# A change to a kernel

A Trainium2 kernel in raw Bass. Each change is traced through the code before it is run; then its result is given, and at the end why.

## The inputs

From the reference program:

~~~python
D_MODEL = 2048
BATCH = 1
SEQ = 256
DEPTH = 1
HEAD_DIM = 128
N_GDN_HEADS = 8
N_MOBA_HEADS = 8
GDN_WIDTH = N_GDN_HEADS * HEAD_DIM
MOBA_WIDTH = N_MOBA_HEADS * HEAD_DIM
MIX_WIDTH = GDN_WIDTH + MOBA_WIDTH
IN_PROJ_WIDTH = 4 * GDN_WIDTH + 2 * N_GDN_HEADS + 3 * MOBA_WIDTH
GDN_CONV = 4
GDN_CHUNK = 64
MOBA_BLOCK = 256
MOBA_TOPK = 3
MOBA_Q_CHUNK = 64
REL_BUCKETS = 32
REL_MAX_DIST = 128
MEM_LEN = 256
N_XATTN_HEADS = 4
XATTN_WIDTH = N_XATTN_HEADS * HEAD_DIM
D_FF = 5632
FFN_CONV = 3
EPS = 1e-6
NEG = -1e30
DEPTH_2 = 2
N_A_LAYERS = max(DEPTH_2 // 2, 1)
N_B_LAYERS = DEPTH_2 - N_A_LAYERS
SSM_EXPAND = 2
D_INNER = SSM_EXPAND * D_MODEL
SSM_HEAD_DIM = 64
SSM_HEADS = D_INNER // SSM_HEAD_DIM
SSM_GROUPS = 8
D_STATE = 128
D_CONV = 4
CHUNK = 128
GN = SSM_GROUPS * D_STATE
CONV_DIM = D_INNER + 2 * GN
D_IN_PROJ = D_INNER + CONV_DIM + SSM_HEADS
ATT_HEAD_DIM = 64
ATT_HEADS = D_MODEL // ATT_HEAD_DIM
KV_HEADS = 4
Q_PER_KV = ATT_HEADS // KV_HEADS
WINDOW = 128
def setup_inputs(seed=0):
    out = dict(first_inputs(seed))
    for name, value in second_inputs(seed + 1).items():
        if name != "x":
            out[name + "_2"] = value
    return out
def setup_inputs(seed=0):
    import zlib
    import numpy as np
    out = dict(_drawn_inputs(seed))
    spreads = {}
    factors = {'gdn_norm_g': 7.437,
     'moba_norm_g': 4.18,
     'xattn_norm_g': 8.0,
     'mem_norm_g': 8.0,
     'ffn_norm_g': 4.477,
     'ffn_conv_b': 6.281,
     'a_conv_b_2': 6.036,
     'a_d_2': 2.733,
     'a_norm_w_2': 64.003,
     'kv_b_2': 8.0,
     'b_q_bias_2': 194.851,
     'b_sinks_2': 36.624}
    for name, (base, spread) in spreads.items():
        noise = np.random.default_rng([zlib.crc32(name.encode()), seed]).standard_normal(out[name].shape)
        drawn = base * np.exp(spread * noise) if base else spread * noise
        out[name] = __import__('jax').numpy.asarray(drawn.astype(out[name].dtype))
    for name, factor in factors.items():
        out[name] = (out[name] * factor).astype(out[name].dtype)
    return out
~~~

## The kernel

This version passes the check below. Parts that the changes do not touch are left out, as marked.

~~~python
import math
from collections import deque
from contextlib import ExitStack
import concourse.bass as bass
from concourse import mybir
import numpy as np
F32 = mybir.dt.float32
F32R = mybir.dt.float32r
I32 = mybir.dt.int32
ACT = mybir.ActivationFunctionType
ALU = mybir.AluOpType
AX = mybir.AxisListType
STOP = 99
GAPS = (1, 1, 1, 2, 2)
P = 128
S = 256
NEG = -1e30
CK = 8
RAW = 5
HL = 4
AHEAD = 3
ALPHA = 4.0 ** 0.25
PARAMS = [
    ("mix_g", 16), ("xattn_g", 16), ("mem_g", 16), ("ffn_g", 16), ("final_g", 16),
    ("ln_g", 32), ("ln_b", 32), ("gdn_cw", 96), ("gdn_g", 1), ("moba_g", 1),
    ("ffn_cw", 132), ("ffn_cb", 44), ("a_cw", 192), ("a_cb", 48), ("a_nw", 32), ("a_d", 32),
    ("kv_b", 4), ("q_b", 16), ("a_log", 8), ("dt_b", 8), ("dtb2", 1), ("alog2", 1), ("sinks", 32),
]
CONSTS = [
    ("ident", 128), ("U", 128), ("L", 128), ("lev", 7 * 128), ("ones", 128),
    ("caus", 128), ("prev", 128), ("caus2", 128), ("rot", 128), ("invf", 1), ("onehot", 384), ("mhalf", 16),
]
def offsets(table):
    at, out = 0, {}
    for name, n in table:
        out[name] = (at, at + n)
        at += n
    return out, at
POFF, PN = offsets(PARAMS)
COFF, CN = offsets(CONSTS)
def constants():
    i = np.arange(P)
    c = np.zeros((P, CN), np.float32)
    def put(name, v):
        c[:v.shape[0], COFF[name][0]:COFF[name][0] + v.shape[1]] = v
# ... lines 46 to 53 left out
    put("lev", np.concatenate(lev, 1) * 1.0)
    put("ones", np.ones((P, P)))
    put("mhalf", np.full((P, 16), -0.5))
    causal = np.where(i[None, :] <= i[:, None], 0.0, NEG)
# ... lines 58 to 80 left out
    def matmul(self, *a, **k):
        return lambda e: e.matmul(*a, **k)
    def transpose(self, *a, **k):
        return lambda e: e.transpose(*a, **k)
    def activation(self, *a, **k):
        return lambda e: e.activation(*a, **k)
    def tensor_tensor(self, *a, **k):
        return lambda e: e.tensor_tensor(*a, **k)
    def tensor_scalar(self, *a, **k):
        return lambda e: e.tensor_scalar(*a, **k)
    def scalar_tensor_tensor(self, *a, **k):
        return lambda e: e.scalar_tensor_tensor(*a, **k)
    def tensor_copy(self, *a, **k):
        return lambda e: e.tensor_copy(*a, **k)
    def tensor_reduce(self, *a, **k):
        return lambda e: e.tensor_reduce(*a, **k)
    def reciprocal(self, *a, **k):
        return lambda e: e.reciprocal(*a, **k)
    def memset(self, *a, **k):
        return lambda e: e.memset(*a, **k)
    def dma_start(self, *a, **k):
        return lambda e: e.dma_start(*a, **k)
LATER = Later()
class Engine:
    def __init__(self, sem):
        self.sem, self.n, self.ops, self.seen = sem, 0, [], {}
    def __call__(self, fn, *after, inc=True):
# ... lines 108 to 110 left out
        while stack:
            t = stack.pop()
            if t is None:
                continue
            if isinstance(t, list):
# ... lines 116 to 122 left out
        self.n += inc
        self.ops.append((waits, fn and fn(LATER), inc))
        return (self.sem, self.n) if inc else None
class DmaSem:
    def __init__(self, sem):
        self.sem, self.n = sem, 0
    def next(self):
        self.n += 16
        return (self.sem, self.n)
class Buf:
    def __init__(self, ap):
        self.ap, self.w = ap, []
class Pool:
    def __init__(self, name, aps):
        self.name, self.free, self.least = name, deque(Buf(a) for a in aps), len(aps)
    def get(self):
        if not self.free:
            raise RuntimeError(f"no free place in {self.name}")
        self.least = min(self.least, len(self.free) - 1)
        return self.free.popleft()
    def put(self, b, *toks):
        b.w = list(toks)
        self.free.append(b)
def program(nc, d, out, order):
# ... lines 147 to 149 left out
    def sem(name):
        if name not in sems:
            sems[name] = len(sems)
        return sems[name]
    mem = {}
    def sb(name, shape, dt=F32):
        t = ctx.enter_context(nc.sbuf_tensor(name, shape, dt))
        mem[name] = t
        return t
    V, A, G, T, D = (Engine(sem(n)) for n in ("s_dve", "s_act", "s_pool", "s_pe", "s_sp"))
    def bc(ap, n):
        return ap.unsqueeze(2).broadcast_to([ap.shape[0], ap.shape[1], n])
    def rep(ap, n):
        return ap.unsqueeze(1).broadcast_to([ap.shape[0], n, ap.shape[1]])
    XT = sb("XT", [P, 16, S])
    XH = sb("XH", [P, 16, S], F32R)
    XL = sb("XL", [P, 16, S], F32R)
    WR = sb("WR", [P, RAW, CK * P])
    WH = sb("WH", [P, HL, CK * P], F32R)
    WL = sb("WL", [P, HL, CK * P], F32R)
    par = sb("par", [P, PN])
    con = sb("con", [P, CN])
    OH = sb("OH", [P, 16, S], F32R)
    OL = sb("OL", [P, 16, S], F32R)
    KM = sb("KM", [P, 4, S])
    VM = sb("VM", [P, 4, 2, P])
    RB = sb("RB", [P, S])
    ACC = sb("ACC", [P, S])
# ... lines 178 to 184 left out
    with nc.sbuf_tensor("OX", [P, 12, S], F32R) as OX:
        pass
    t2x = sb("t2x", [P, 6, 512])
    def pc(name, i=0, n=1):
        return par[:, POFF[name][0] + i:POFF[name][0] + i + n]
    def cc(name, i=0, n=P, p=P):
        return con[0:p, COFF[name][0] + i:COFF[name][0] + i + n]
    ident, U, L, ones = cc("ident"), cc("U"), cc("L"), cc("ones")
    banks = [ctx.enter_context(nc.psum_tensor(f"b{i}", [P, 512], F32)) for i in range(8)]
    PB = Pool("big banks", [b[:, :] for b in banks[0:3]])
    PS = Pool("small banks", [b[:, :] for b in banks[3:8]])
    T2 = Pool("T2", [t2s[:, i, :] for i in range(12)]
              + [t2x[:, i, :] for i in range(6)])
    borrowed = list(T2.free)[12:]
    T1 = Pool("T1", [t1s[:, i, :] for i in range(10)])
    CV = Pool("CV", [cvs[:, i, :] for i in range(3)])
    SM = Pool("SM", [sms[:, i, :] for i in range(24)])
    OS = [Buf((OH[:, i, :], OL[:, i, :])) for i in range(16)]
    OS += [Buf((OX[:, 2 * i, :], OX[:, 2 * i + 1, :])) for i in range(6)]
    s_par = DmaSem(sem("s_par"))
    def load(dst, src, s, *after):
        t = s.next()
        D(lambda e: (e.dma_start(dst, src), 16, t[0]), *after, inc=False)
        return t
    load(par[:, :], d["params"], s_par)
    PAR = (s_par.sem, 16)
# ... lines 211 to 215 left out
    def chunk_src(key):
        name, m, k0, k1, nm = key
        if nm == 1:
            return d[name][m, :, k0:k1, :].rearrange("p k c -> p (k c)"), (k1 - k0) * P
        return d[name][m:m + nm, :, :, :].rearrange("m p k c -> p m (k c)"), nm * (k1 - k0) * P
    def issue(i):
        src, n = chunk_src(order[i])
        s = i % RAW
        dst = WR[:, s, 0:n]
        if order[i][4] > 1:
            dst = dst.rearrange("p (m x) -> p m x", m=order[i][4])
        raw_tok[i] = load(dst, src, raw_sem[s], raw_free[s])
    def split(i):
        n = chunk_src(order[i])[1]
        r, s = i % RAW, i % HL
        w, h, l = WR[:, r, 0:n], WH[:, s, 0:n], WL[:, s, 0:n]
        th = A(lambda e: e.activation(h, w, ACT.Copy), raw_tok[i], hl_free[s])
        tl = V(lambda e: e.tensor_tensor(l, w, h.bitcast(F32), ALU.subtract), raw_tok[i], hl_free[s], th)
        raw_free[r] = [th, tl]
        split_tok[i] = [th, tl]
    def pump(upto):
        while state["split"] < min(upto, len(order)):
            while state["issued"] < min(state["split"] + RAW, len(order)):
                issue(state["issued"])
                state["issued"] += 1
            split(state["split"])
            state["split"] += 1
            while state["issued"] < min(state["split"] + RAW, len(order)):
                issue(state["issued"])
                state["issued"] += 1
    def use(key):
        i = state["used"]
        state["used"] += 1
        seq.append(key)
        if order is not None:
            assert order[i] == key
            pump(i + AHEAD + (not late[0]))
        return i, WH[:, i % HL, :], WL[:, i % HL, :], split_tok.get(i)
    late = [True]
    def more(i):
        if order is not None and late[0]:
            pump(i + 1 + AHEAD)
    def used(i, t):
        hl_free[i % HL] = [t]
# ... lines 260 to 281 left out
    def begin(g, gap=1, first=1):
        small.append((g, gap, turn[0] + first))
    def drain(left=0):
        while evacs or len(small) > left:
            slot()
    def product(name, m, xs, kt, evac, M=P, nm=1, kparts=None):
        bank = PB.get()
        ps = bank.ap[0:M, 0:S]
        if kparts is None:
            kparts = [(k, min(k + CK, kt)) for k in range(0, kt, CK)]
        t = None
        for k0, k1 in kparts:
            i, h, l, st = use((name, m, k0, k1, 1))
            for k in range(k0, k1):
# ... lines 296 to 301 left out
                t = T(lambda e, a=wl, b=xh, g=g: e.matmul(ps, a, b, start=False, stop=g),
                      inc=(k == k1 - 1))
                if k == k0 + 3 and k < k1 - 1:
                    slot()
                    more(i)
# ... lines 307 to 320 left out
                T(lambda e, p=ps, a=wh, b=xh, f=(k == 0): e.matmul(p, a, b, start=f, stop=False),
                  st, xt, bank.w, inc=False)
                T(lambda e, p=ps, a=wh, b=xl: e.matmul(p, a, b, start=False, stop=False), inc=False)
                t = T(lambda e, p=ps, a=wl, b=xh, g=(k == kt - 1): e.matmul(p, a, b, start=False, stop=g),
                      inc=(k == kt - 1))
            PB.put(bank, *evac(m + j, ps, t))
        used(i, t)
        slot()
    xtok = [None] * 16
    x_last = [None]
    def xs(k):
        return XH[:, k, :], XL[:, k, :], xtok[k]
    def split_x(k, src, g, t):
        th = A(lambda e: e.activation(XH[:, k, :], src, ACT.Copy, scale=g), t, x_last[0], PAR)
        tl = V(lambda e: e.scalar_tensor_tensor(XL[:, k, :], src, g, XH[:, k, :].bitcast(F32),
                                                ALU.mult, ALU.subtract), th, x_last[0], t, PAR)
        xtok[k] = [th, tl]
        return [th, tl]
    acc = {"t": None, "r": []}
    def add_square(k, src, t, E=None):
        b = T1.get()
        if E is G:
            ta = G(lambda e: e.tensor_tensor(b.ap, src, src, ALU.mult), t, b.w)
        else:
            ta = A(lambda e: e.activation(b.ap, src, ACT.Square), t, b.w)
        if k == 0:
            acc["t"] = G(lambda e: e.tensor_copy(ACC[:, :], b.ap), ta, acc["r"])
        else:
            acc["t"] = G(lambda e: e.tensor_tensor(ACC[:, :], ACC[:, :], b.ap, ALU.add), ta, acc["t"])
        T1.put(b, acc["t"])
        return ta
    def rsq(ps_ap, n, scale, eps, post, tps):
        b, c = SM.get(), SM.get()
        t1 = V(lambda e: e.tensor_scalar(b.ap[:, 0:n], ps_ap, scale, eps, ALU.mult, ALU.add), tps, b.w)
        t3 = G(lambda e: e.tensor_tensor(c.ap[:, 0:n], b.ap[:, 0:n], cc("mhalf", 0, n), ALU.pow), t1, c.w)
        SM.put(b, t3)
        if post != 1.0:
            t3 = G(lambda e: e.tensor_scalar(c.ap[:, 0:n], c.ap[:, 0:n], post, None, ALU.mult), t3)
        return c, t3, t1
    def rows(cols, n, tcols, bank, M=P, rhs=None):
        t = None
        for u in range(n):
            t = T(lambda e, u=u: e.matmul(bank.ap[0:M, u * P:(u + 1) * P],
                                          cols[:, u:u + 1].broadcast_to([P, M]),
                                          ident if rhs is None else rhs, start=True, stop=True),
                  tcols, bank.w, PAR, inc=(u == n - 1))
        return t
    def token_scale(scale, eps, post, dst, tdst):
        bank = PS.get()
        for c in range(2):
            t = T(lambda e, c=c: e.matmul(bank.ap[:, c:c + 1], ACC[:, c * P:(c + 1) * P], ones[:, 0:1],
                                          start=True, stop=True), acc["t"], bank.w, inc=(c == 1))
        acc["r"] = [t]
        b, tb, tr = rsq(bank.ap[:, 0:2], 2, scale, eps, post, t)
        PS.put(bank, tr)
        yield
        bank = PS.get()
        t = rows(b.ap, 2, tb, bank)
        SM.put(b, t)
        tw = V(lambda e: e.tensor_copy(dst, bank.ap[:, 0:S]), t, tdst)
        PS.put(bank, tw)
        return tw
    def transpose4(srcs, toks, bank, Kp=P):
        for i, s in enumerate(srcs):
            t = T(lambda e, i=i, s=s: e.transpose(bank.ap[:, i * P:i * P + s.shape[0]], s,
                                                  cc("ident", 0, s.shape[0], s.shape[0])),
                  toks, bank.w, PAR, inc=(i == len(srcs) - 1))
        return t
    if order is not None:
        issue(0)
        state["issued"] = 1
    s_x = [DmaSem(sem(f"s_x{i}")) for i in range(4)]
    XLD = [load(XT[:, 4 * i:4 * i + 4, :], d["xT"][:, 4 * i:4 * i + 4, :], s_x[i]) for i in range(4)]
    rb_free = []
    x_use = []
    RT = None
    s_con = DmaSem(sem("s_con"))
    while order is not None and state["issued"] < 3:
        issue(state["issued"])
        state["issued"] += 1
    load(con[:, :], d["consts"], s_con)
    load(relp[:, :], d["rel"], s_con)
    CON = load(posb[:, :], d["positions"], s_con)
    def norm_steps(eps=1e-6):
        nonlocal RT
        RT = yield from token_scale(1.0 / 2048, eps, 1.0, RB[:, :], rb_free)
    def start_norm():
        begin(norm_steps(), 1, 2)
    for k in range(16):
        if order is not None and k % 5 == 0:
            split(k // 5) if k < 15 else None
            state["split"] = min(k // 5 + 1, 3)
# ... lines 413 to 416 left out
    V(None, CON, inc=False)
    G(None, CON, inc=False)
    s_tb = DmaSem(sem("s_tb"))
    def toeplitz():
        bank = PS.get()
        t = T(lambda e: e.matmul(bank.ap[0:8, 0:384], relp[:, :], cc("onehot", 0, 384, 33), start=True, stop=True),
              bank.w)
        b2 = T2.get()
        t = A(lambda e: e.activation(b2.ap[0:8, 0:384], bank.ap[0:8, 0:384], ACT.Copy), t, b2.w)
        PS.put(bank, t)
        load(d["scratch"][:, :, :], b2.ap[0:8, 0:384].unsqueeze(1).broadcast_to([8, P, 384]), s_tb, t)
        T2.put(b2, TB_W)
        return
        yield
    TB_W = (s_tb.sem, 16)
    bank_ba = PS.get()
    ba_i, ba_h, ba_l, ba_st = use(("w_ba", 0, 0, 2, 1))
    def small_product(width_, M, bank, hh, ll, st):
        t = None
        for k in range(16):
            wh, wl = hh[:, k * M:(k + 1) * M], ll[:, k * M:(k + 1) * M]
            xh, xl, xt = xs(k)
            ps = bank.ap[0:M, 0:S]
            T(lambda e, a=wh, b=xh, f=(k == 0): e.matmul(ps, a, b, start=f, stop=False), st, xt, bank.w, inc=False)
            T(lambda e, a=wh, b=xl: e.matmul(ps, a, b, start=False, stop=False), inc=False)
            t = T(lambda e, a=wl, b=xh, g=(k == 15): e.matmul(ps, a, b, start=False, stop=g), inc=(k == 15))
        return t
    t = small_product(16, 16, bank_ba, ba_h, ba_l, ba_st)
    used(ba_i, t)
    T(None, CON, inc=False)
    begin(toeplitz())
    start_norm()
    while RT is None:
        slot()
    b1 = T1.get()
    t = V(lambda e, b=b1: e.tensor_tensor(b.ap[0:16, :], bank_ba.ap[0:16, 0:S], RB[0:16, :], ALU.mult), t, RT, b1.w)
    PS.put(bank_ba, t)
    bank = PS.get()
# ... lines 455 to 458 left out
    def hc(b):
        return b.ap[:, 0:16].rearrange("p (h c) -> p h c", c=2)
    t1 = A(lambda e: e.activation(hc(beta), psv[:, 0:8, :], ACT.Tanh, scale=0.5), t, beta.w)
    t2 = V(lambda e: e.tensor_scalar(beta.ap[:, 0:16], beta.ap[:, 0:16], 0.5, 0.5, ALU.mult, ALU.add), t1)
    BETA = t2
    t3 = V(lambda e: e.tensor_tensor(hc(sa), psv[:, 8:16, :], bc(pc("dt_b", 0, 8), 2), ALU.add), t, t1, PAR, sa.w)
    PS.put(bank, t1, t3)
    def softplus(x, u, w, shape, t):
        ta = A(lambda e: e.activation(u, x, ACT.Abs), t)
        ta = A(lambda e: e.activation(u, u, ACT.Exp, scale=-1.0), ta)
        tv = V(lambda e: e.tensor_scalar(w, u, 1.0, None, ALU.add), ta)
        tx = V(lambda e: e.tensor_scalar(x, x, 0.0, None, ALU.max), ta)
        r = shape[0]
        tr = V(lambda e: e.tensor_scalar(r, w, -1.0, 1e-30, ALU.add, ALU.max), tv)
        tr = V(lambda e: e.reciprocal(r, r), tr)
        tr = V(lambda e: e.tensor_tensor(u, u, r, ALU.mult), tr)
        tl = A(lambda e: e.activation(w, w, ACT.Ln), tr)
        tl = V(lambda e: e.tensor_tensor(u, u, w, ALU.mult), tl)
        return V(lambda e: e.tensor_tensor(x, x, u, ALU.add), tl, tx)
    x0 = sa.ap[:, 0:16]
    sd = SM.get()
    t = softplus(x0, sb_.ap[:, 0:16], sc.ap[:, 0:16], (sd.ap[:, 0:16],), [t3, sb_.w, sc.w, sd.w])
    ta = A(lambda e: e.activation(sd.ap[:, 0:8], pc("a_log", 0, 8), ACT.Exp), t, PAR)
    t = V(lambda e: e.scalar_tensor_tensor(hc(gg), hc(sa), -1.0, bc(sd.ap[:, 0:8], 2), ALU.mult, ALU.mult),
          t, ta, gg.w)
    GG = t
    for b in (sa, sb_, sc, sd):
        SM.put(b, t)
    def conv_silu(ps, t, cw, i, K, dst, bias, tdst, hold, key):
        b = CV.get()
        z = G(lambda e: e.memset(b.ap[:, 0:K - 1], 0.0), b.w)
        t1 = V(lambda e: e.tensor_tensor(b.ap[:, K - 1:K - 1 + S], ps, RB[:, :], ALU.mult), t, RT, b.w)
        evacs.append(conv_rest(b, z, t1, cw, i, K, dst, bias, tdst, hold, key))
        return [t1]
    def conv_rest(b, z, t1, cw, i, K, dst, bias, tdst, hold, key):
        yield
        y = T1.get()
        if bias is None:
            tt = A(lambda e: e.activation(y.ap, b.ap[:, K - 1:K - 1 + S], ACT.Copy, scale=pc(cw, i * K + K - 1)),
                   t1, y.w, PAR)
        else:
# ... lines 500 to 506 left out
        ta = A(lambda e: e.activation(th.ap, y.ap, ACT.Tanh, scale=0.5), tt, th.w)
# ... lines 508 to 512 left out
    def gate_rest(y, t1, dst, tdst, hold, key):
        yield
        th = T1.get()
        ta = A(lambda e: e.activation(th.ap, y.ap, ACT.Tanh, scale=0.5), t1, th.w)
        yield
        hold[key] = V(lambda e: e.scalar_tensor_tensor(dst, th.ap, 1.0, y.ap, ALU.add, ALU.mult), ta, tdst)
        T1.put(y, hold[key])
        T1.put(th, hold[key])
    def store_out(i, src, tsrc, release, mul=None):
        h, l = OS[i].ap
        ta = A(lambda e: e.activation(h, src, ACT.Copy), tsrc, OS[i].w)
        tv = V(lambda e: e.tensor_tensor(l, src, h.bitcast(F32), ALU.subtract), ta, tsrc, OS[i].w)
        OS[i].t = [ta, tv]
        release(ta, tv)
    def u4(ap):
        return ap.rearrange("p (u t) -> p u t", u=4)
    def gdn_pair(pr, Q, K, Vv, Z, hold):
# ... lines 530 to 541 left out
        bank = PS.get()
        for j, s_ in enumerate((sq, sk)):
            for u in range(4):
                t = T(lambda e, j=j, u=u, s_=s_: e.matmul(bank.ap[:, 4 * j + u:4 * j + u + 1],
                                                          s_.ap[:, u * P:(u + 1) * P], ones[:, 0:1],
                                                          start=True, stop=True),
                      t1, t2, bank.w, inc=(j == 1 and u == 3))
        T2.put(sq, t)
        T2.put(sk, t)
# ... lines 551 to 553 left out
        bank = PS.get()
        t = T(lambda e: e.matmul(bank.ap, L, gu.ap, start=True, stop=True), tgu, bank.w)
        dec = T2.get()
        ta = A(lambda e: e.activation(dec.ap, bank.ap, ACT.Exp), t, dec.w)
# ... lines 558 to 560 left out
        bank = PS.get()
        t = T(lambda e: e.matmul(bank.ap[:, 0:S], ones, u4(gu.ap)[:, 1::2, :], start=True, stop=True), bank.w,
              inc=False)
        g2 = gg.ap[:, 2 * h0:2 * h0 + 4].rearrange("p (h c) -> p h c", c=2)[:, :, 0]
# ... lines 565 to 571 left out
        bank = PS.get()
        t = rows(r8.ap[:, 0:4], 4, tr, bank)
        tq = V(lambda e: e.tensor_tensor(Q.ap, Q.ap, bank.ap, ALU.mult), t)
        PS.put(bank, tq)
        bank2 = PS.get()
        t = rows(r8.ap[:, 4:8], 4, tr, bank2)
        SM.put(r8, t)
        tk = V(lambda e: e.tensor_tensor(K.ap, K.ap, bank2.ap, ALU.mult), t)
        PS.put(bank2, tk)
        bank3 = PS.get()
        t = rows(bcol, 4, BETA, bank3)
# ... lines 583 to 586 left out
        bank = PS.get()
# ... lines 588 to 593 left out
        bank = PS.get()
# ... lines 595 to 602 left out
        bank = PS.get()
# ... lines 604 to 607 left out
        AT = T2.get()
        tat = V(lambda e: e.tensor_tensor(AT.ap, bank.ap, dec.ap, ALU.mult), t, tdec, AT.w)
        PS.put(bank, tat)
        bank2 = PS.get()
        for u in range(4):
            c = slice(u * P, (u + 1) * P)
            t = T(lambda e, c=c: e.matmul(bank2.ap[:, c], K.ap[:, c], Q.ap[:, c], start=True, stop=True),
                  tk, tq, bank2.w, inc=(u == 3))
        tdk = t
        tqk = V(lambda e: e.tensor_tensor(dec.ap, bank2.ap, dec.ap, ALU.mult), t, tat)
        PS.put(bank2, tqk)
        qk = dec
        def half(ap):
            return u4(ap)[:, 1::2, :]
        def h2(ap):
            return ap.rearrange("p (h t) -> p h t", h=2)
        kbg, qd = T1.get(), T1.get()
        tkbg = G(lambda e: e.tensor_tensor(h2(kbg.ap), half(kb.ap), h2(eg.ap), ALU.mult), teg, tkb, kbg.w)
        tqd = G(lambda e: e.tensor_tensor(h2(qd.ap), half(Q.ap), h2(eg.ap), ALU.mult), teg, tq, qd.w)
        T1.put(eg, tqd)
        T2.put(kb, tkbg, tdk)
        T2.put(K, tdk)
        T2.put(Q, tdk, tqd)
        ao = T2.get()
        tao = V(lambda e: e.tensor_tensor(u4(ao.ap), u4(AT.ap), rep(cc("lev", 0, P), 4), ALU.mult), tat, ao.w)
        yield
        bank = PS.get()
        t = transpose4([ao.ap[:, u * P:(u + 1) * P] for u in range(4)], tao, bank)
        Tm, TT = T2.get(), T2.get()
        tT = V(lambda e: e.tensor_tensor(u4(Tm.ap), rep(ident, 4), u4(bank.ap), ALU.subtract), t, Tm.w)
        tTT = V(lambda e: e.tensor_tensor(u4(TT.ap), rep(ident, 4), u4(ao.ap), ALU.subtract), tao, TT.w)
        PS.put(bank, tT)
        rd = [t, tTT]
        for l in range(1, 7):
            tao = G(lambda e, l=l: e.tensor_tensor(u4(ao.ap), u4(AT.ap), rep(cc("lev", l * P, P), 4), ALU.mult),
                    tat, rd)
            yield
            bank = PS.get()
            for u in range(4):
                c = slice(u * P, (u + 1) * P)
                t = T(lambda e, c=c: e.matmul(bank.ap[:, c], ao.ap[:, c], Tm.ap[:, c], start=True, stop=True),
                      tao, tT, bank.w, inc=(u == 3))
            rd = [t]
            pm = T2.get()
            tp = A(lambda e, pm=pm, b=bank: e.activation(pm.ap, b.ap, ACT.Copy), t, pm.w)
            PS.put(bank, tp)
            yield
            t3 = None
            if l < 6:
                bank = PS.get()
                for u in range(4):
                    c = slice(u * P, (u + 1) * P)
                    t = T(lambda e, c=c, pm=pm, b=bank: e.matmul(b.ap[:, c], TT.ap[:, c], pm.ap[:, c],
                                                                 start=True, stop=True),
                          tp, tTT, bank.w, inc=(u == 3))
            bank2 = PS.get()
            for u in range(4):
                c = slice(u * P, (u + 1) * P)
                t3 = T(lambda e, c=c, pm=pm, b=bank2: e.matmul(b.ap[:, c], pm.ap[:, c], TT.ap[:, c],
                                                               start=True, stop=True),
                       tp, tTT, bank2.w, inc=(u == 3))
            T2.put(pm, t3)
            if l < 6:
                tT = V(lambda e, b=bank: e.tensor_tensor(Tm.ap, Tm.ap, b.ap, ALU.subtract), t, tT)
                PS.put(bank, tT)
            tTT = V(lambda e, b=bank2: e.tensor_tensor(TT.ap, TT.ap, b.ap, ALU.subtract), t3, tTT)
            PS.put(bank2, tTT)
        T2.put(AT, tao)
        T2.put(ao, rd)
        T2.put(Tm, t)
        yield
        bank = PS.get()
        for j in range(2):
            u = slice(2 * j * P, (2 * j + 1) * P)
            t = T(lambda e, j=j, u=u: e.matmul(bank.ap[:, j * P:(j + 1) * P], TT.ap[:, u], Vv.ap[:, u],
                                               start=True, stop=True), tTT, tvb, bank.w, inc=(j == 1))
        v0 = T1.get()
        tv0 = A(lambda e: e.activation(v0.ap, bank.ap[:, 0:S], ACT.Copy), t, v0.w)
        PS.put(bank, tv0)
        yield
        bank = PS.get()
        for j in range(2):
            c = slice(j * P, (j + 1) * P)
            t = T(lambda e, c=c: e.matmul(bank.ap[:, c], kdt.ap[:, c], v0.ap[:, c], start=True, stop=True),
                  tv0, tkdt, bank.w, inc=(j == 1))
        T1.put(kdt, t)
        st = T1.get()
        tst = A(lambda e: e.activation(st.ap, bank.ap[:, 0:S], ACT.Copy), t, st.w)
        PS.put(bank, tst)
        yield
        bank = PS.get()
# ... lines 699 to 703 left out
        xx = T1.get()
        txx = V(lambda e: e.tensor_tensor(h2(xx.ap), half(Vv.ap), h2(bank.ap[:, 0:S]), ALU.subtract), t, tvb, xx.w)
        PS.put(bank, txx)
        yield
        bank = PS.get()
        for j in range(2):
            c = slice(j * P, (j + 1) * P)
            u = slice((2 * j + 1) * P, (2 * j + 2) * P)
            t = T(lambda e, c=c, u=u: e.matmul(bank.ap[:, c], TT.ap[:, u], xx.ap[:, c], start=True, stop=True),
                  txx, bank.w, inc=(j == 1))
        T1.put(xx, t)
        T2.put(TT, t)
        T2.put(Vv, t)
        v1 = T1.get()
        tv1 = A(lambda e: e.activation(v1.ap, bank.ap[:, 0:S], ACT.Copy), t, v1.w)
        PS.put(bank, tv1)
        yield
        bo = PS.get()
        for j in range(2):
            c = slice(j * P, (j + 1) * P)
            o0 = bo.ap[:, 2 * j * P:(2 * j + 1) * P]
            o1 = bo.ap[:, (2 * j + 1) * P:(2 * j + 2) * P]
            T(lambda e, c=c, o=o0, j=j: e.matmul(o, v0.ap[:, c], qk.ap[:, 2 * j * P:(2 * j + 1) * P],
                                                 start=True, stop=True), tv0, tqk, bo.w, inc=False)
            T(lambda e, c=c, o=o1: e.matmul(o, st.ap[:, c], qd.ap[:, c], start=True, stop=False),
              tst, tqd, inc=False)
            t = T(lambda e, c=c, o=o1, j=j: e.matmul(o, v1.ap[:, c], qk.ap[:, (2 * j + 1) * P:(2 * j + 2) * P],
                                                     start=False, stop=True), tv1, inc=(j == 1))
        for b in (v0, st, qd, v1):
            T1.put(b, t)
        T2.put(qk, t)
        yield from gated_norm(bo, t, Z, tz, [h0, h0 + 1], pc("gdn_g"), 0.5)
    def gated_norm(bo, t, Z, tz, outs, g, post):
        sq = T2.get()
        ta = A(lambda e: e.activation(sq.ap, bo.ap, ACT.Square), t, sq.w)
        if Z is None:
            Z = T2.get()
            tz_ = V(lambda e: e.tensor_scalar(Z.ap, bo.ap, g, None, ALU.mult), t, ta, PAR, Z.w)
        else:
            tz_ = V(lambda e: e.scalar_tensor_tensor(Z.ap, bo.ap, g, Z.ap, ALU.mult, ALU.mult), t, ta, tz, PAR)
        PS.put(bo, ta, tz_)
        yield
        bank = PS.get()
        for u in range(4):
            t = T(lambda e, u=u: e.matmul(bank.ap[:, u:u + 1], sq.ap[:, u * P:(u + 1) * P], ones[:, 0:1],
                                          start=True, stop=True), ta, bank.w, inc=(u == 3))
        T2.put(sq, t)
        r, tr, trd = rsq(bank.ap[:, 0:4], 4, 1.0 / P, 1e-6, post, t)
        PS.put(bank, trd)
        yield
        bank = PS.get()
        t = rows(r.ap[:, 0:4], 4, tr, bank)
        SM.put(r, t)
        tf = V(lambda e: e.tensor_tensor(Z.ap, Z.ap, bank.ap, ALU.mult), t, tz_)
        PS.put(bank, tf)
        rel = []
        for j in range(2):
            store_out(outs[j], Z.ap[:, j * S:(j + 1) * S], tf, lambda *a: rel.extend(a))
        T2.put(Z, *rel)
    for pr in range(4):
        Q, K, Vv, Z = (T2.get() for _ in range(4))
        tt = {}
        for nm_, B, base in (("q", Q, 0), ("k", K, 8), ("v", Vv, 16)):
            for j in range(2):
                m = base + 2 * pr + j
                def ev(ps, t, B=B, j=j, m=m, nm_=nm_):
                    return conv_silu(ps, t, "gdn_cw", m, 4, B.ap[:, j * S:(j + 1) * S], None, B.w, tt, nm_)
                x_last[0] = product("w_in", m, xs, 16, ev)
        for j in range(2):
            def ev(ps, t, j=j, Z=Z, tt=tt):
                y = T1.get()
                t1 = V(lambda e: e.tensor_tensor(y.ap, ps, RB[:, :], ALU.mult), t, RT, y.w)
                evacs.append(gate_rest(y, t1, Z.ap[:, j * S:(j + 1) * S], Z.w, tt, "z"))
                return [t1]
            x_last[0] = product("w_in", 24 + 2 * pr + j, xs, 16, ev)
        drain()
        begin(gdn_pair(pr, Q, K, Vv, Z, tt), GAPS[0])
    def attention_pair(pr, Q, K, Vb, tq, tk, tv_):
        lgs = []
        bank = PS.get()
        t = transpose4([Vb.ap[:, u * P:(u + 1) * P] for u in range(4)], tv_, bank)
        T2.put(Vb, t)
        vt = T2.get()
        tvt = A(lambda e: e.activation(vt.ap, bank.ap, ACT.Copy), t, vt.w)
        PS.put(bank, tvt)
        tb = []
        for j in range(2):
            b = T1.get()
            src = d["toep"](2 * pr + j)
            tb.append((b, load(b.ap, src, tb_sems[(2 * pr + j) % 2], TB_W, b.w)))
        yield
        for j in range(2):
# ... lines 796 to 804 left out
            lg = T2.get()
            b, ttb = tb[j]
            t0 = V(lambda e, b=b: e.scalar_tensor_tensor(lg.ap[:, 0:P], bank.ap[:, 0:P], P ** -0.5, b.ap[:, P:S],
                                                         ALU.mult, ALU.add), t, ttb, lg.w)
# ... lines 809 to 829 left out
    def softmax384(rows_):
        work = []
        for lg, t1, t0, sink in rows_:
            m = SM.get()
            ta = V(lambda e: e.tensor_reduce(m.ap[:, 0:1], lg.ap[:, 0:P], AX.X, ALU.max), t0, m.w)
            ta = V(lambda e: e.tensor_reduce(m.ap[:, 1:2], lg.ap[:, P:3 * P], AX.X, ALU.max), t1, ta)
            if sink is not None:
                ta = V(lambda e: e.tensor_scalar(m.ap[:, 2:4], m.ap[:, 0:2], sink, -1.0, ALU.max, ALU.mult), ta, PAR)
            else:
# ... lines 839 to 843 left out
            ts = None
            if sink is not None:
                ts = A(lambda e: e.activation(m.ap[:, 6:8], m.ap[:, 2:4], ACT.Exp, bias=sink), ta)
            work.append((lg, m, te, ts))
        yield
        out = []
        for lg, m, te, ts in work:
            if ts is not None:
                te = V(lambda e: e.tensor_tensor(m.ap[:, 4:6], m.ap[:, 4:6], m.ap[:, 6:8], ALU.add), te, ts)
            tr = V(lambda e: e.reciprocal(m.ap[:, 8:10], m.ap[:, 4:6]), te)
            if out:
                A(lambda e: e.activation(lg.ap[:, 0:P], lg.ap[:, 0:P], ACT.Copy, scale=m.ap[:, 8:9]), tr)
                tn = A(lambda e: e.activation(lg.ap[:, P:3 * P], lg.ap[:, P:3 * P], ACT.Copy, scale=m.ap[:, 9:10]),
                       tr)
            else:
# ... lines 859 to 864 left out
    def by_key(lgs):
        out = []
        for lg, tp in lgs:
            bank = PS.get()
            t = transpose4([lg.ap[:, i * P:(i + 1) * P] for i in range(3)], tp, bank)
            T2.put(lg, t)
            pt = T2.get()
            tpt = A(lambda e, pt=pt, b=bank: e.activation(pt.ap[:, 0:384], b.ap[:, 0:384], ACT.Copy), t, pt.w)
            PS.put(bank, tpt)
            out.append((pt, tpt))
        yield
        return out
    tb_sems = [DmaSem(sem("s_tb0")), DmaSem(sem("s_tb1"))]
    def plain_evac(B, j, tt, key):
        def ev(ps, t):
            tt[key] = V(lambda e: e.tensor_tensor(B.ap[:, j * S:(j + 1) * S], ps, RB[:, :], ALU.mult), t, RT, B.w)
            return [tt[key]]
        return ev
    for pr in range(4):
# ... lines 884 to 888 left out
        drain(1)
        begin(attention_pair(pr, Q, K, Vb, tt["q"], tt["k"], tt["v"]), GAPS[1])
    rb_free = [(V.sem, V.n)]
    xtw = [x_use + [XLD[k // 4]] for k in range(16)]
    def residual(m, first=None, last=None, base=None):
        def f(ps, t):
            src = XT[:, m, :]
            t1 = V(lambda e: e.tensor_tensor(src, src, ps, ALU.add), t, xtw[m])
            xtw[m] = [t1]
            if last is not None:
                last(m, t1)
            return [t1]
        return f
    def to_next(g, E=G):
        def f(m, t):
            ta = add_square(m, XT[:, m, :], t, E)
            xtw[m] = [t, ta] + split_x(m, XT[:, m, :], pc(g, m), t)
        return f
    def os_part(places):
        def f(k):
            b = OS[places[k]]
            return b.ap[0], b.ap[1], b.t
        return f
    def project(name, places, parts, last, kt, kparts=None, part=0):
        t = None
        for m in range(16):
            t = product(name, part * 16 + m, os_part(places), kt, residual(m, last=last), kparts=kparts)
        for p in places:
            OS[p].w = [t]
# ... lines 918 to 930 left out
    def mem_tiles(ks):
        def fetch(k):
            b = T1.get()
            return b, load(b.ap, d["memT"][:, k, :], m_sems[k % 4], b.w)
        following = fetch(ks[0])
        yield
        for k in ks:
# ... lines 938 to 941 left out
            h, l = OS[mplace[k]].ap
            ta = A(lambda e: e.activation(h, raw.ap, ACT.Copy, scale=pc("mem_g", k)), tl, OS[mplace[k]].w)
            tv = V(lambda e: e.scalar_tensor_tensor(l, raw.ap, pc("mem_g", k), h.bitcast(F32),
                                                    ALU.mult, ALU.subtract), ta, tl, OS[mplace[k]].w)
            OS[mplace[k]].t = [ta, tv]
            ts = G(lambda e: e.tensor_tensor(sq.ap, raw.ap, raw.ap, ALU.mult), tl, sq.w)
            T1.put(raw, tv, ta, ts)
            yield
            for c in range(2):
                mst["t"] = T(lambda e: e.matmul(bankM.ap[:, c:c + 1], sq.ap[:, c * P:(c + 1) * P], ones[:, 0:1],
                                                start=(k == 0 and c == 0), stop=(k == 15 and c == 1),
                                                skip_group_check=True), ts, bankM.w, inc=(c == 1))
            T1.put(sq, mst["t"])
# ... lines 955 to 960 left out
    def xattn_head(h, q, tq):
        bank = PS.get()
# ... lines 963 to 968 left out
        ta = V(lambda e: e.tensor_reduce(m.ap[:, 0:2], bank.ap.rearrange("p (c k) -> p c k", c=2), AX.X, ALU.max),
               t, m.w)
        ta = V(lambda e: e.tensor_scalar(m.ap[:, 2:4], m.ap[:, 0:2], -sc_, None, ALU.mult), ta)
# ... lines 972 to 983 left out
        yield
        bank2 = PS.get()
        t = transpose4([lg.ap[:, i * P:(i + 1) * P] for i in (0, 2, 1, 3)], tn, bank2)
        T2.put(lg, t)
        pt = T2.get()
        tp = A(lambda e: e.activation(pt.ap, bank2.ap, ACT.Copy), t, pt.w)
        PS.put(bank2, tp)
        yield
# ... lines 992 to 1002 left out
    def mem_rest():
        yield from mem_tiles((14, 15))
        b, tb, tr = rsq(bankM.ap[:, 0:2], 2, 1.0 / 2048, 1e-6, 1.0, mst["t"])
        PS.put(bankM, tr)
        yield
        bank = PS.get()
        t = rows(b.ap, 2, tb, bank)
        SM.put(b, t)
        mst["r"] = V(lambda e: e.tensor_copy(rbm.ap, bank.ap[:, 0:S]), t, rbm.w)
        PS.put(bank, mst["r"])
# ... lines 1013 to 1023 left out
            def later():
                bank = PS.get()
                tt = transpose4([b.ap[:, 0:P], b.ap[:, P:S]], tv, bank)
                T1.put(b, tt)
                ta = A(lambda e: e.activation(VM[:, m - 4, :, :].rearrange("p a b -> p (a b)"),
                                              bank.ap[:, 0:S], ACT.Copy), tt)
                PS.put(bank, ta)
                vm_t[m - 4] = ta
                return
                yield
# ... lines 1034 to 1043 left out
        def ev(ps, t, q=q):
            q.t = V(lambda e: e.tensor_tensor(q.ap, ps, RB[:, :], ALU.mult), t, RT, q.w)
            return [q.t]
# ... lines 1047 to 1056 left out
    def ev2(m, ps, t):
        return residual(m, last=nxt)(ps, t)
# ... lines 1059 to 1067 left out
    def down(part):
        places = [(part % 2) * 11 + i for i in range(11)]
        project("w_down", places, 4, x1last if part == 3 else None, 11, kparts=[(0, 6), (6, 11)], part=part)
# ... lines 1071 to 1075 left out
            def evg(ps, t, gt=gt, m=m, hold=hold):
                return conv_silu(ps, t, "ffn_cw", m, 3, gt.ap[:, 0:S], pc("ffn_cb", m), gt.w, hold, "t")
            def evu(ps, t, gt=gt, m=m, hold=hold, o=(part % 2) * 11 + i):
                tr = G(lambda e: e.tensor_tensor(gt.ap[:, S:2 * S], gt.ap[:, 0:S], RB[:, :], ALU.mult),
                       hold["t"], RT)
                t1 = V(lambda e: e.scalar_tensor_tensor(gt.ap[:, 0:S], ps, 0.5, gt.ap[:, S:2 * S],
                                                        ALU.mult, ALU.mult), t, tr)
                store_out(o, gt.ap[:, 0:S], t1, lambda *a: T2.put(gt, *a))
                return [t1]
# ... lines 1085 to 1097 left out
    bank = PS.get()
# ... lines 1099 to 1112 left out
    TOK = None
    def steps_of_time(bank, t):
        nonlocal TOK
        dtb, da, u1, u2 = (T1.get() for _ in range(4))
        H = 64
# ... lines 1118 to 1122 left out
        ta = A(lambda e: e.activation(sA.ap[0:H, 0:1], pc("alog2")[0:H, :], ACT.Exp), PAR, sA.w)
# ... lines 1124 to 1131 left out
        bank = PS.get()
# ... lines 1133 to 1138 left out
        TOK = V(lambda e: e.tensor_copy(tok[:, :, :, :].rearrange("p a b c -> p (a b c)"), bank.ap[:, 0:256]), tt)
# ... lines 1140 to 1148 left out
    def ssm_group(g, XS, BC, ZZ, hold):
# ... lines 1150 to 1153 left out
        def xt_(i):
            return XS[i // 2].ap[:, (i % 2) * S:(i % 2 + 1) * S]
        B_, C_ = BC.ap[:, 0:S], BC.ap[:, S:2 * S]
        bank = PS.get()
# ... lines 1158 to 1184 left out
        bank = PS.get()
        t = T(lambda e: e.matmul(bank.ap[:, 0:8], L, tok[:, 1, 0, hs], start=True, stop=True), TOK, bank.w)
        ds = SM.get()
        ta = A(lambda e: e.activation(ds.ap[:, 0:8], bank.ap[:, 0:8], ACT.Exp), t, ds.w)
# ... lines 1189 to 1195 left out
        bank = PS.get()
# ... lines 1197 to 1212 left out
        bank = PS.get()
# ... lines 1214 to 1220 left out
        Y = [T2.get(), T2.get()]
# ... lines 1222 to 1281 left out
        ta = A(lambda e: e.activation(sq.ap, Y[0].ap, ACT.Square), ty[0], sq.w)
# ... lines 1283 to 1287 left out
        bank = PS.get()
# ... lines 1289 to 1297 left out
        bank = PS.get()
# ... lines 1299 to 1308 left out
        PS.put(bank, t1)
    def ssm_part(p, last=None):
        project("a_w_out", [(8 * p + i) % 16 for i in range(8)], 4, last, 8, part=p)
    mu_acc = {}
    def ln_last(m, t):
        if m == 0:
            acc["t"] = G(lambda e: e.tensor_copy(ACC[:, :], XT[:, 0, :]), t, acc["r"])
        else:
            acc["t"] = G(lambda e: e.tensor_tensor(ACC[:, :], ACC[:, :], XT[:, m, :], ALU.add), t, acc["t"])
        xtw[m] = [t, acc["t"]]
    ROPE = None
    rope_tab = []
    def rotary():
# ... lines 1322 to 1354 left out
        ROPE = t
# ... lines 1356 to 1358 left out
    for g in range(8):
        BC = T2.get()
        XS = [T2.get(), T2.get()]
# ... lines 1362 to 1365 left out
            def ev(ps, t, dst=dst, B=B, m=m, idx=idx):
                return conv_silu(ps, t, "a_cw", m, 4, dst, pc("a_cb", m), B.w, tt, "bc" if idx < 2 else "x")
            x_last[0] = product("a_w_in", 32 + m, xs, 16, ev)
        ZZ = [T2.get(), T2.get()]
        for i in range(4):
            def ev(ps, t, i=i):
                z = ZZ[i // 2]
                y = T1.get()
                t1 = V(lambda e: e.tensor_tensor(y.ap, ps, RB[:, :], ALU.mult), t, RT, y.w)
                evacs.append(gate_rest(y, t1, z.ap[:, (i % 2) * S:(i % 2 + 1) * S], z.w, tt, "z"))
                return [t1]
# ... lines 1377 to 1386 left out
    def layer_norm(layer, after):
        bank = PS.get()
# ... lines 1389 to 1393 left out
        bank = PS.get()
        tmu = []
        for m in range(0, 16, 2):
            pair = XT[:, m:m + 2, :]
            E = G if m in (4, 10) else V
# ... lines 1399 to 1410 left out
        b, tb, tr = rsq(bank.ap[:, 0:2], 2, 1.0 / 2048, 1e-5, 1.0, t)
        PS.put(bank, tr)
        bank = PS.get()
# ... lines 1414 to 1417 left out
        for m in range(0, 16, 2):
            pair = XT[:, m:m + 2, :]
            E = G if m % 8 == 6 else V
# ... lines 1421 to 1431 left out
    def after1(m, t):
        th = A(lambda e: e.activation(XH[:, m, :], XT[:, m, :], ACT.Copy), t, x_last[0])
        E = G if m % 2 else V
        tl = E(lambda e: e.tensor_tensor(XL[:, m, :], XT[:, m, :], XH[:, m, :].bitcast(F32), ALU.subtract),
               th, x_last[0], t)
        xtok[m] = [th, tl]
        xtw[m] = [th, tl]
# ... lines 1439 to 1444 left out
    KD = [KM[:, i, :] for i in range(4)]
    kd_t = [None] * 4
    s_kd = DmaSem(sem("s_kd"))
    VD = VM
    def rope(src, tsrc, dst, tdst):
        bank = PS.get()
        t = T(lambda e: e.matmul(bank.ap[:, 0:S], cc("rot"), src, start=True, stop=True), tsrc, bank.w)
        u = T1.get()
        t1 = V(lambda e: e.tensor_tensor(u.ap, bank.ap[:, 0:S], rope_tab[0].ap[:, 0:S], ALU.mult), t, ROPE, u.w)
        PS.put(bank, t1)
        t2 = G(lambda e: e.tensor_tensor(dst, src, rope_tab[0].ap[:, S:2 * S], ALU.mult), tsrc, t, ROPE, tdst)
        t3 = G(lambda e: e.tensor_tensor(dst, dst, u.ap, ALU.add), t1, t2)
        T1.put(u, t3)
        return t3
# ... lines 1459 to 1485 left out
    KDT = kd_t[3]
# ... lines 1487 to 1531 left out
        def evg(ps, t, gt=gt, hold=hold):
            th = T1.get()
            ta = A(lambda e: e.activation(th.ap, ps, ACT.Tanh, scale=0.5), t, th.w)
            hold["g"] = V(lambda e: e.scalar_tensor_tensor(gt.ap, th.ap, 1.0, ps, ALU.add, ALU.mult), ta, gt.w)
            T1.put(th, hold["g"])
            return [hold["g"]]
        def evq(ps, t, q=q, hold=hold, ti=ti):
            hold["q"] = V(lambda e: e.tensor_scalar(q.ap, ps, pc("q_b", ti), None, ALU.add), t, PAR, q.w)
            return [hold["q"]]
# ... lines 1541 to 1549 left out
def finish_program(v):
    XT, xtw, load, DS, sem, d = v["XT"], v["xtw"], v["load"], DmaSem, v["sem"], v["d"]
    s_out = DS(sem("s_out"))
    for j in range(8):
        t = load(v["out"][:, 2 * j:2 * j + 2, :], XT[:, 2 * j:2 * j + 2, :], s_out, xtw[2 * j], xtw[2 * j + 1])
    v["D"](None, t, (v["s_tb"].sem, 16), inc=False)
    return v
def emit(nc, v):
    with v["ctx"]:
        handles = {i: v["ctx"].enter_context(nc.semaphore(name)) for name, i in v["sems"].items()}
        block = v["ctx"].enter_context(nc.Block())
        def play(eng, e):
            for waits, fn, inc in e.ops:
                for s, val in waits:
                    eng.wait_ge(handles[s], val)
                if fn is None:
                    continue
                if isinstance(fn, tuple):
                    fn[0](eng).then_inc(handles[fn[2]], fn[1])
                elif inc:
                    fn(eng).then_inc(handles[e.sem], 1)
                else:
                    fn(eng)
        @block.sync
        def _(eng):
            play(eng, v["D"])
        @block.vector
        def _(eng):
            play(eng, v["V"])
        @block.scalar
        def _(eng):
            play(eng, v["A"])
        @block.gpsimd
        def _(eng):
            play(eng, v["G"])
        @block.tensor
        def _(eng):
            play(eng, v["T"])
def tiles(w):
    k, m = w.shape
    return np.ascontiguousarray(w.reshape(k // P, P, m // P, P).transpose(2, 1, 0, 3))
def parts(w, n):
    return np.concatenate([tiles(x) for x in np.split(w, n, axis=0)])
def cols(v):
    return v.reshape(-1, P).T
def taps(w):
    k, c = w.shape
    return w.reshape(k, c // P, P).transpose(2, 1, 0).reshape(P, -1)
def lay(x):
# ... lines 1599 to 1620 left out
    p = {
# ... lines 1622 to 1629 left out
        "dtb2": cols(np.tile(a["a_dt_bias_2"][0], 2)), "alog2": cols(np.tile(a["a_log_2"][0], 2)),
# ... lines 1631 to 1637 left out
def kernel(**inputs):
# ... lines 1639 to 1641 left out
    def build(order):
        nc = _bacc.Bacc("TRN2", target_bir_lowering=False, num_devices=1)
        d = {n: nc.dram_tensor(n, v.shape, mybir.dt.from_np(v.dtype), kind="ExternalInput").ap()
             for n, v in arrays.items()}
        scratch = nc.dram_tensor("scratch", (8, P, 384), F32, kind="Internal")
        d["scratch"] = scratch.ap()
        d["toep"] = lambda h: bass.AP(scratch, h * P * 384 + 127, [[383, P], [1, S]])
        out = nc.dram_tensor("out", (P, 16, S), F32, kind="ExternalOutput").ap()
        return nc, program(nc, d, out, order)
# ... lines 1651 to 1658 left out
~~~

## The check

Each version is built for the chip and then run in the instruction-level simulator with its race detector on. The run must end, and the outputs must be finite and agree with the reference within bounds. A version can fail by a data race, a semaphore race, a deadlock, NaN or inf, wrong values, a read of memory that it has not written, or a refusal by the build. The simulator fills memory that was never written with NaN and refuses most reads of bytes that still belong to an earlier tile.

## Change 1, to the kernel above

~~~diff
--- before.py
+++ after.py
@@ -11,7 +11,7 @@
 ALU = mybir.AluOpType
 AX = mybir.AxisListType
 STOP = 99
-GAPS = (1, 1, 1, 2, 2)
+GAPS = (1, 2, 1, 2, 2)
 P = 128
 S = 256
 NEG = -1e30
@@ -339,10 +339,13 @@
     acc = {"t": None, "r": []}
     def add_square(k, src, t, E=None):
         b = T1.get()
-        if E is G:
+        if E is G and k < 15:
             ta = G(lambda e: e.tensor_tensor(b.ap, src, src, ALU.mult), t, b.w)
         else:
             ta = A(lambda e: e.activation(b.ap, src, ACT.Square), t, b.w)
+        if k == 15:
+            acc["last"] = b, ta
+            return ta
         if k == 0:
             acc["t"] = G(lambda e: e.tensor_copy(ACC[:, :], b.ap), ta, acc["r"])
         else:
@@ -367,9 +370,13 @@
         return t
     def token_scale(scale, eps, post, dst, tdst):
         bank = PS.get()
+        b, tb = acc["last"]
         for c in range(2):
-            t = T(lambda e, c=c: e.matmul(bank.ap[:, c:c + 1], ACC[:, c * P:(c + 1) * P], ones[:, 0:1],
-                                          start=True, stop=True), acc["t"], bank.w, inc=(c == 1))
+            T(lambda e, c=c: e.matmul(bank.ap[:, c:c + 1], ACC[:, c * P:(c + 1) * P], ones[:, 0:1],
+                                      start=True, stop=False), acc["t"], bank.w, inc=False)
+            t = T(lambda e, c=c, b=b: e.matmul(bank.ap[:, c:c + 1], b.ap[:, c * P:(c + 1) * P], ones[:, 0:1],
+                                               start=False, stop=True), tb, inc=(c == 1))
+        T1.put(b, t)
         acc["r"] = [t]
         b, tb, tr = rsq(bank.ap[:, 0:2], 2, scale, eps, post, t)
         PS.put(bank, tr)
@@ -639,39 +646,46 @@
         PS.put(bank, tT)
         rd = [t, tTT]
         for l in range(1, 7):
+            def blocks(ap, odd, l=l):
+                return ap.rearrange("p (m two b) -> p m two b", two=2, b=1 << l)[:, :, odd, :]
+            def packed(ap, l=l):
+                return ap.rearrange("p (m b) -> p m b", b=1 << l)
             tao = G(lambda e, l=l: e.tensor_tensor(u4(ao.ap), u4(AT.ap), rep(cc("lev", l * P, P), 4), ALU.mult),
                     tat, rd)
+            pm = T2.get()
+            tz0 = G(lambda e, pm=pm, blocks=blocks: e.memset(blocks(pm.ap, 1), 0.0), pm.w)
             yield
             bank = PS.get()
             for u in range(4):
                 c = slice(u * P, (u + 1) * P)
-                t = T(lambda e, c=c: e.matmul(bank.ap[:, c], ao.ap[:, c], Tm.ap[:, c], start=True, stop=True),
+                t = T(lambda e, c=c, u=u, blocks=blocks: e.matmul(bank.ap[:, u * 64:(u + 1) * 64], ao.ap[:, c],
+                                                                  blocks(Tm.ap[:, c], 0), start=True, stop=True),
                       tao, tT, bank.w, inc=(u == 3))
             rd = [t]
-            pm = T2.get()
-            tp = A(lambda e, pm=pm, b=bank: e.activation(pm.ap, b.ap, ACT.Copy), t, pm.w)
+            tp = A(lambda e, pm=pm, b=bank, blocks=blocks, packed=packed: e.activation(
+                blocks(pm.ap, 0), packed(b.ap[:, 0:S]), ACT.Copy), t, pm.w, tz0)
             PS.put(bank, tp)
             yield
             t3 = None
+            bank = PS.get()
             if l < 6:
-                bank = PS.get()
                 for u in range(4):
                     c = slice(u * P, (u + 1) * P)
-                    t = T(lambda e, c=c, pm=pm, b=bank: e.matmul(b.ap[:, c], TT.ap[:, c], pm.ap[:, c],
-                                                                 start=True, stop=True),
+                    t = T(lambda e, c=c, u=u, pm=pm, b=bank, blocks=blocks: e.matmul(
+                        b.ap[:, u * 64:(u + 1) * 64], TT.ap[:, c], blocks(pm.ap[:, c], 0), start=True, stop=True),
                           tp, tTT, bank.w, inc=(u == 3))
-            bank2 = PS.get()
             for u in range(4):
                 c = slice(u * P, (u + 1) * P)
-                t3 = T(lambda e, c=c, pm=pm, b=bank2: e.matmul(b.ap[:, c], pm.ap[:, c], TT.ap[:, c],
-                                                               start=True, stop=True),
-                       tp, tTT, bank2.w, inc=(u == 3))
+                t3 = T(lambda e, c=c, u=u, pm=pm, b=bank, blocks=blocks: e.matmul(
+                    b.ap[:, S + u * 64:S + (u + 1) * 64], pm.ap[:, c], blocks(TT.ap[:, c], 1), start=True, stop=True),
+                       tp, tTT, bank.w, inc=(u == 3))
             T2.put(pm, t3)
             if l < 6:
-                tT = V(lambda e, b=bank: e.tensor_tensor(Tm.ap, Tm.ap, b.ap, ALU.subtract), t, tT)
-                PS.put(bank, tT)
-            tTT = V(lambda e, b=bank2: e.tensor_tensor(TT.ap, TT.ap, b.ap, ALU.subtract), t3, tTT)
-            PS.put(bank2, tTT)
+                tT = V(lambda e, b=bank, blocks=blocks, packed=packed: e.tensor_tensor(
+                    blocks(Tm.ap, 0), blocks(Tm.ap, 0), packed(b.ap[:, 0:S]), ALU.subtract), t, tT)
+            tTT = V(lambda e, b=bank, blocks=blocks, packed=packed: e.tensor_tensor(
+                blocks(TT.ap, 1), blocks(TT.ap, 1), packed(b.ap[:, S:2 * S]), ALU.subtract), t3, tTT)
+            PS.put(bank, tT, tTT)
         T2.put(AT, tao)
         T2.put(ao, rd)
         T2.put(Tm, t)
@@ -734,6 +748,7 @@
         T2.put(qk, t)
         yield from gated_norm(bo, t, Z, tz, [h0, h0 + 1], pc("gdn_g"), 0.5)
     def gated_norm(bo, t, Z, tz, outs, g, post):
+        Z0 = Z
         sq = T2.get()
         ta = A(lambda e: e.activation(sq.ap, bo.ap, ACT.Square), t, sq.w)
         if Z is None:
@@ -751,6 +766,8 @@
         r, tr, trd = rsq(bank.ap[:, 0:4], 4, 1.0 / P, 1e-6, post, t)
         PS.put(bank, trd)
         yield
+        if Z0 is not None:
+            yield
         bank = PS.get()
         t = rows(r.ap[:, 0:4], 4, tr, bank)
         SM.put(r, t)
~~~

### Trace

1. The hunks, in order.
- `GAPS[1]` goes from 1 to 2. It is the gap given to `begin(attention_pair(...))`.
- `add_square`: for k = 15 the square always runs on A. The tile and its token go to `acc["last"]`, and the add into `ACC` and the `T1.put` are skipped.
- `token_scale`: per column c there are two accumulating matmuls, `ACC` then `b`. After them comes `T1.put(b, t)`.
- The level loop in `gdn_pair`: new helpers `blocks` and `packed`. `pm` is taken before the yield, and its odd blocks are memset by G. Products are 64 columns wide per unit. Both correction products go into one bank (columns 0:256 and 256:512) instead of two, and the updates touch half of `Tm` and half of `TT`.
- `gated_norm`: `Z0` is kept, and one extra `yield` is taken when a gate was passed.

2. `GAPS[1]`. The scheduler body `slot` is left out. `drain(1)` before each `begin(attention_pair...)` still bounds the pending list to one generator. How many T1 and T2 tiles overlap under the new gap cannot be formed from the printed lines.

3. `add_square`. At k = 0 G copies into `ACC`, and k = 1..14 add. At k = 15, `acc["last"] = b, ta; return ta`, with `acc["t"]` still k = 14's token. `ACC` then holds 15 squares, and the 16th is in `b`. The callers need `ta` as the reader of `XT[:, 15, :]`, and it is still returned. `project` walks m = 0..15, so k = 15 is indeed last in those passes. `b` is written by A's Square after `b.w`, a legal ScalarE write into SBUF.

4. `token_scale`. For c = 0: `ACC` with `start=True, stop=False` into column 0, waiting on `acc["t"]` and `bank.w`, then `b` with `start=False`, waiting on `tb`. For c = 1 the same into column 1. Does the second `start=True` lose column 0? The Trainium skill's PSUM page says that a first matmul clears the written bits over the whole bank but not the data. Column 0's pair is complete before c = 1 begins, and matmuls run in program order, so its sum stays.

The lambdas bind `b=b` and are evaluated at the call, so the later rebinding by `rsq` does no harm. `T1.put(b, t)` carries the last matmul's token. `acc["r"] = [t]` covers both columns' reads of `ACC`. One more T1 tile is held between k = 15 and the norm's first step. T1 has 10 places, and the norm starts two turns later; the peak then is not printed.

5. The algebra of the level loop. `AT` has the key on partitions and the query along the free axis, so `ao.T` is the strictly lower level mask of A. At level l with b = 2^l, its rows lie in odd blocks and its columns in even blocks, given the usual halving masks; the lines that build `lev` are left out. `Tm` is block diagonal in blocks of b, so `ao.T @ Tm` is nonzero only in even columns. Then Tm·A·Tm has nonzero columns only in even blocks, and its transpose only in odd blocks. The choices `blocks(Tm,0)`, `blocks(pm,0)` and `blocks(TT,1)` agree with that.

6. Shapes. At l = 1, a 128-column slice gives `[128, 32, 2]`, 64 columns, into `bank.ap[:, u*64:(u+1)*64]`. Over 512 columns m = 128, and `packed(b.ap[:, 0:256])` is `[128, 128, 2]`, an equal shape. At l = 3, b = 8 and both have m = 32. At l = 6, b = 64, the slice has m = 1 and the whole has m = 4; 256/64 = 4 as well. Unit u's 64 packed columns fall on its own blocks, because 128 is a multiple of 2b. A three-dimensional moving operand against a flat output already appears in `u4(gu.ap)[:, 1::2, :]`. Offsets reach 256 + 256 = 512 columns, exactly one bank.

7. Is `pm` wholly written before it is read as stationary? The odd blocks come from `tz0` after `pm.w`. The even blocks come from `tp`, which waits on `t, pm.w, tz0`. The third group waits on `tp`, so both halves have landed. `T2.put(pm, t3)` is after both readers on the PE. The next level's `pm` memset waits on the `.w` of the place it takes. No NaN enters here.

8. `Tm` and `TT` hazards. `tT` writes even blocks of `Tm` after `t`, which follows the first product that read `Tm`. `tTT` writes odd blocks of `TT` after `t3`, and both groups that read `TT` are earlier in PE order. At l = 6 only the TT half is produced, in columns 256:512, and `T2.put(Tm, t)` carries the first product, `Tm`'s last reader.

9. The shared bank. Before, the two groups had `bank` and `bank2`, with V reading `bank` while PE filled `bank2`. Now at l = 1..5 there is one `bank = PS.get()`. PE issues four matmuls into columns 0:256, the last incrementing to some value n (`t`). It then issues four more into columns 256:512, the last giving n+1 (`t3`). The second group's waits are `tp, tTT, bank.w`, all already met by the first group, so PE goes straight on.

V's `tT` waits on `t, tT` only, so it may start at PE value n. It reads `packed(b.ap[:, 0:S])` of the same bank on all 128 partitions. Does any wait put it after n+1? `t3` is named only in `tTT`, which stands behind `tT` on V. Does any wait put PE's second group behind `tT`? None of its operands or waits names `tT`. So a VectorE read and TensorE writes of one bank, in the same four quadrants, stand unordered.

10. Do disjoint columns excuse it? The Trainium skill's PSUM page says a TensorE write and a VectorE access to one bank and quadrant at the same time raise a collision, disjoint columns included, and that the hardware does not arbitrate. The printed code elsewhere orders such pairs by hand. `t3` in the beta step waits on A's `t1` though they read different columns of `psv`, and `tz_` in `gated_norm` waits on `ta` though both only read `bo`. The new pair has no such link.

Timing favours overlap: at the moment of n, four fp32 matmuls are still to be streamed, and V's read of 256 elements begins then unless V is busy. This recurs for five levels in each of four pairs. `PS.put(bank, tT, tTT)` guards only the next owner.

11. `gated_norm`. At the extra yield no PSUM bank is held: `PS.put(bank, trd)` has come before and the next `PS.get()` after. `r` and `Z` live one step longer, with `rows` still waiting on `tr`. `Z0` is taken before `Z` is replaced, so attention callers with None skip the yield. Harmless by itself.

12. Weighing. The arithmetic, shapes and buffer reuse hold on the printed lines. The one fault is the merged bank: `tT` reads it while the `t3` group writes it, first reached at l = 1 of the first pair and repeated often. It would be met as a PSUM bank conflict, before any output is compared. The remaining doubt is whether the detector treats different columns of a bank as conflicting. The forecast is a data race of the bank kind.

Verdict before the run: it fails with a data race (chance of passing: 27 in 100).

### Result

The version failed with a data race.

~~~text
PsumBankConflict: PSUM bank conflict (core 0): DVE READ(b6) and the earlier PE WRITE(b6) both use PSUM bank 6, partitions 0-31, and nothing orders them: the earlier instruction is PE instruction #626 and engine DVE is only synchronized with PE instructions through #622.
Prior Instruction I-15350 :  PE Matmult out=[dt.float32@b6_set+448:[[512, 128], [1, 64]]] in=[dt.float32@t2x_set+2946:[[3072, 128], [4, 32], [1, 2]], dt.float32@t2s_set+384:[[6144, 128], [1, 128]]] start_tensor_calc=True stop_tensor_calc=True tile_size=(128, 128) tile_position=(0, 0)  update:S[s_pe]++1
Current Instruction I-2826 : DVE TensorTensor wait:S[s_pe]>=39 out=[dt.float32@t2x_set+2048:[[3072, 128], [4, 128], [1, 2]]] in=[dt.float32@t2x_set+2048:[[3072, 128], [4, 128], [1, 2]], dt.float32@b6_set:[[512, 128], [1, 256]]] op=AluOpType.subtract  update:S[s_dve]++1
~~~

## Trying a fix

Step 9 found this. Columns 448:512 of b6 are the `t3` group's u = 3 product, PE #626, at l = 1. The DVE subtraction is `tT`, waiting for `s_pe` at 39 and ordered only through #622, four instructions earlier. `tT` must wait on `t3`.

~~~diff
--- before.py
+++ after.py
@@ -683,5 +683,5 @@
             if l < 6:
                 tT = V(lambda e, b=bank, blocks=blocks, packed=packed: e.tensor_tensor(
-                    blocks(Tm.ap, 0), blocks(Tm.ap, 0), packed(b.ap[:, 0:S]), ALU.subtract), t, tT)
+                    blocks(Tm.ap, 0), blocks(Tm.ap, 0), packed(b.ap[:, 0:S]), ALU.subtract), t3, tT)
             tTT = V(lambda e, b=bank, blocks=blocks, packed=packed: e.tensor_tensor(
                 blocks(TT.ap, 1), blocks(TT.ap, 1), packed(b.ap[:, S:2 * S]), ALU.subtract), t3, tTT)
~~~

`t3` is the last TensorE write to the shared bank and follows `t` in PE order, so both subtractions now start after every write. The `t3` group waits on nothing from `tT` of its own level, so no cycle forms. No tile, bank or increment is added. What remains is a second fault hidden behind the first, in later passes through `token_scale` or under the new gap. The traced lines show none, which favours passing. Chance of passing: 88 in 100.

The patched version passed the check.

The pass confirms that `tT` waiting on `t3` removes the conflict, and the check found no later fault behind it; the patched version was not run on a chip. The patch cures the fault. It gives up the overlap between the update of `Tm` and the second product group, and keeps the change's single bank. Taking a second bank again would also separate them, but would undo that part. The `GAPS` and `gated_norm` hunks were not tested alone.

## Why change 1 failed

The deciding rule is in the Trainium skill's PSUM page: accesses by two engines to one bank and quadrant must be ordered, even at disjoint columns. Before the change the second group wrote `bank2`, a different bank, so waiting on `t` was enough. A chip would be harmed where the accesses overlap: the page gives `PSUM_COLLISION`, with mostly wrong data for the reader.

The trace in hindsight. Step 9 decided it, and step 10 supplied the rule that disjoint columns do not excuse the pair.

The first result settles step 12's doubt, whether the detector treats different columns as conflicting: it does. The patched version keeps the rest of the change, so the open T1 and T2 occupancy of steps 2 and 4 and the halving masks assumed in step 5 caused no failure there. Those steps rested on left-out lines: `slot`, parts of `attention_pair` and the lines building `lev`.

One wording in step 9 is too wide: `t3` is not named only in `tTT`, since `T2.put(pm, t3)` names it as well, but that binds only the next owner of `pm`'s place and does not order `tT`.

To carry over. When two matmul groups that had a PSUM bank each are merged into one, check that every VectorE or ScalarE read of the first group's columns is ordered against the second group's writes in the same quadrants, for example by waiting for the last matmul into that bank, because disjoint columns do not separate the engines.
